# A change to a kernel

A Trainium2 kernel in Tile. Each change is traced through the code before it is run; then its result is given, and at the end why.

## The inputs

From the reference program:

~~~python
D_MODEL = 1024
BATCH = 1
SEQ = 1024
DEPTH = 2
N_MIXERS = 2
EXPAND = 2
BRANCH_WIDTH = EXPAND * D_MODEL
MEM_HEADS = 4
MEM_HEAD_DIM = 128
MEM_WIDTH = MEM_HEADS * MEM_HEAD_DIM
MIX_WIDTH = BRANCH_WIDTH - MEM_WIDTH
MEM_TOKENS = 256
DA_QK_DIM = 64
DA_V_DIM = 2 * DA_QK_DIM
DA_HEADS = MIX_WIDTH // DA_V_DIM
Q_BLOCK = 128
ROPE_THETA = 10000.0
POOL_WINDOWS = (2, 4, 8, 16)
N_POOL_GROUPS = len(POOL_WINDOWS)
POOL_GROUP_WIDTH = MIX_WIDTH // N_POOL_GROUPS
N_ATTN_LAYERS = (DEPTH + 1) // 2
N_POOL_LAYERS = DEPTH // 2
ATTN_IN_WIDTH = 3 * MIX_WIDTH + MEM_WIDTH + BRANCH_WIDTH
POOL_IN_WIDTH = MIX_WIDTH + MEM_WIDTH + BRANCH_WIDTH
POS_OFFSET_MAX = 1024
EPS = 1e-6
kernel_name = 'hybrid_diffattn_multiscale_pool_memcross'
_drawn_inputs = setup_inputs
def setup_inputs(seed: int = 0) -> dict:
    key = jax.random.key(seed)
    ks = jax.random.split(key, 16)
    f32 = jnp.float32
    x = jax.random.normal(ks[0], (BATCH, SEQ, D_MODEL), f32)
    mem = jax.random.normal(ks[1], (BATCH, MEM_TOKENS, D_MODEL), f32)
    offsets = jax.random.randint(ks[2], (BATCH, 1), 0, POS_OFFSET_MAX, dtype=jnp.int32)
    positions = (offsets + jnp.arange(SEQ, dtype=jnp.int32)[None, :]).astype(jnp.int32)
    ln_g = 1.0 + 0.02 * jax.random.normal(ks[3], (DEPTH, D_MODEL), f32)
    attn_w_in = jax.random.normal(ks[4], (N_ATTN_LAYERS, D_MODEL, ATTN_IN_WIDTH), f32) * D_MODEL ** -0.5
    attn_lambda = 0.1 * jax.random.normal(ks[5], (N_ATTN_LAYERS, 4, DA_QK_DIM), f32)
    attn_subln_g = 1.0 + 0.02 * jax.random.normal(ks[6], (N_ATTN_LAYERS, DA_V_DIM), f32)
    pool_w_in = jax.random.normal(ks[7], (N_POOL_LAYERS, D_MODEL, POOL_IN_WIDTH), f32) * D_MODEL ** -0.5
    pool_w_group = jax.random.normal(ks[8], (N_POOL_LAYERS, N_POOL_GROUPS, POOL_GROUP_WIDTH, POOL_GROUP_WIDTH), f32) * POOL_GROUP_WIDTH ** -0.5
    pool_scale = 1.0 + 0.02 * jax.random.normal(ks[9], (N_POOL_LAYERS, MIX_WIDTH), f32)
    mem_norm_g = 1.0 + 0.02 * jax.random.normal(ks[10], (D_MODEL,), f32)
    mem_w_kv = jax.random.normal(ks[11], (DEPTH, D_MODEL, 2 * MEM_WIDTH), f32) * D_MODEL ** -0.5
    w_out = jax.random.normal(ks[12], (DEPTH, BRANCH_WIDTH, D_MODEL), f32) * BRANCH_WIDTH ** -0.5
    final_g = 1.0 + 0.02 * jax.random.normal(ks[13], (D_MODEL,), f32)
    return {'x': x, 'mem': mem, 'positions': positions, 'ln_g': ln_g,
            'attn_w_in': attn_w_in, 'attn_lambda': attn_lambda, 'attn_subln_g': attn_subln_g,
            'pool_w_in': pool_w_in, 'pool_w_group': pool_w_group, 'pool_scale': pool_scale,
            'mem_norm_g': mem_norm_g, 'mem_w_kv': mem_w_kv, 'w_out': w_out, 'final_g': final_g}
def setup_inputs(seed=0):
    import zlib
    import numpy as np
    out = dict(_drawn_inputs(seed))
    spreads = {}
    factors = {'ln_g': 2.925,
     'attn_subln_g': 6.533,
     'pool_scale': 7.1,
     'mem_norm_g': 8.0,
     'final_g': 2.74}
    for name, (base, spread) in spreads.items():
        noise = np.random.default_rng([zlib.crc32(name.encode()), seed]).standard_normal(out[name].shape)
        drawn = base * np.exp(spread * noise) if base else spread * noise
        out[name] = __import__('jax').numpy.asarray(drawn.astype(out[name].dtype))
    for name, factor in factors.items():
        out[name] = (out[name] * factor).astype(out[name].dtype)
    return out
~~~

## The kernel

This version passes the check below. Parts that the changes do not touch are left out, as marked.

~~~python
import math
from contextlib import ExitStack
import numpy as np
import concourse.bacc as bacc
import concourse.bass as bass
import concourse.tile as tile
from concourse import mybir
from concourse.bass_utils import run_bass_kernel_spmd
F32 = mybir.dt.float32
F32R = mybir.dt.float32r
BF16 = mybir.dt.bfloat16
I32 = mybir.dt.int32
# ... lines 13 to 17 left out
P = 128
D = 1024
S = 1024
KT = D // P
HALF = 512
NH = 12
MH = 4
# ... lines 25 to 42 left out
class Trunk:
# ... lines 44 to 47 left out
    def build(self):
# ... lines 49 to 58 left out
        with ExitStack() as ctx:
            self.const = ctx.enter_context(tc.tile_pool(name="const", bufs=1))
            self.wpool = ctx.enter_context(tc.tile_pool(name="weights", bufs=2))
            self.hpool = ctx.enter_context(tc.tile_pool(name="hidden", bufs=1))
            self.ps = ctx.enter_context(tc.tile_pool(name="psum", bufs=1, space=PSUM))
# ... lines 64 to 73 left out
    def pj(self, name):
        return self.ps.tile([P, HALF], F32, tag="pj", bufs=2, name=name)
    def tb(self, name):
        return self.ps.tile([P, HALF], F32, tag="t", bufs=2, name=name)
    def sb(self, name):
# ... lines 79 to 82 left out
        wf = self.wpool.tile([P, D], F32, tag="wf", name=f"wf_{name}")
# ... lines 84 to 87 left out
    def load_split(self, wf, name, cols=D, dve=0, parts=1):
        nc = self.nc
        wh = self.wpool.tile([P, D], F32R, tag="wh", name=f"wh_{name}")
# ... lines 91 to 103 left out
    def step(self, n):
        self.owed += n
        while self.owed >= 1:
            self.owed -= 1
            self.count += 1
            if next(self.stream, None) is None:
# ... lines 110 to 113 left out
    def mark(self, name):
        def run(w):
            self.marks.add(name)
            yield True
        self.jobs.append((lambda: None, run))
        self.between(lambda: None)
    def between(self, fn):
# ... lines 121 to 123 left out
        self.jobs.append((lambda: None, run))
    def drain(self, name):
        while name not in self.marks:
            if next(self.stream, None) is None:
# ... lines 128 to 138 left out
    def projection(self, src, name, evac, halves=(1, 0)):
        def run(w):
            for half in halves:
                yield from self.project(w, half, name, evac, self.sb if name == "v0" else None)
        self.jobs.append((lambda: self.load_w(src, name), run))
    def projection_pair(self, specs, first, second):
        held = []
        def load(src, name):
            w = self.load_w(src, name)
            held.append(w)
# ... lines 149 to 157 left out
        for (src, name, _), run in zip(specs, (run_first, run_second)):
            self.jobs.append((lambda src=src, name=name: load(src, name), run))
    def project(self, w, half, name, evac, bank=None):
        wh, wl = w
        out = (bank or self.pj)(f"{name}{half}")
# ... lines 163 to 171 left out
    def rsqrt_small(self, pool, ms, n, tag, rest=None):
        x = pool.tile([P, n], F32, tag=f"rsx{tag}", name=f"rsx{tag}")
        self.nc.vector.tensor_scalar(x, ms if rest is None else rest, EPS, None, op0=ALU.add)
        if rest is not None:
            self.nc.vector.tensor_tensor(x, x, ms, op=ALU.add)
        return self.newton(pool, x, n, tag)
    def newton(self, pool, x, n, tag):
# ... lines 179 to 181 left out
        nc.vector.tensor_scalar(
            yi, x.bitcast(I32), -0.5, 1597463007.0, op0=ALU.mult, op1=ALU.add
        )
        y = yi.bitcast(F32)
        for _ in range(3):
            nc.vector.tensor_tensor(u, x, y, op=ALU.mult)
            nc.vector.scalar_tensor_tensor(u, u, -0.5, y, op0=ALU.mult, op1=ALU.mult)
            nc.vector.scalar_tensor_tensor(y, u, 1.5, y, op0=ALU.add, op1=ALU.mult)
        return y
    def mean_square(self, sqs, ones, n, name, bank=None):
        nc = self.nc
        out = (bank or self.tb)(name)
        for j in range(n):
            for i, sq in enumerate(sqs):
                nc.tensor.matmul(
                    out[:, j : j + 1], sq[:, j * P : (j + 1) * P], ones,
                    start=(i == 0), stop=(i == len(sqs) - 1),
                )
        return out[:, :n]
    def diagonals(self, pool, r, n, tag, eng=None):
        nc = self.nc
        eng = eng or nc.gpsimd
        rh = pool.tile([P, n], F32R, tag=f"bh{tag}", name=f"bh{tag}")
        rl = pool.tile([P, n], F32, tag=f"bl{tag}", name=f"bl{tag}")
        nc.vector.tensor_copy(rh, r)
        nc.vector.tensor_tensor(rl, r, rh.bitcast(F32), op=ALU.subtract)
        idb = self.ident.unsqueeze(1).to_broadcast([P, n, P])
        ds = []
        for part in (rh.bitcast(F32), rl):
            d = pool.tile([P, n, P], F32R, tag=f"bd{tag}", bufs=2, name=f"bd{tag}")
            eng.tensor_tensor(
                d, idb, part.unsqueeze(2).to_broadcast([P, n, P]), op=ALU.mult
            )
            ds.append(d)
        return ds
    def spread(self, ds, n, name):
        out = self.tb(name)[:, : n * P]
        for i, d in enumerate(ds):
            self.nc.tensor.matmul(
                out, self.ones_r, d.rearrange("p a b -> p (a b)"), start=(i == 0), stop=(i == 1)
            )
        return out
    def broadcast(self, pool, r, n, tag, eng=None):
        return self.spread(self.diagonals(pool, r, n, tag, eng), n, f"bc{tag}")
    def setup(self):
        nc, tc, a, const = self.nc, self.tc, self.a, self.const
        self.coef = const.tile([P, 2], F32, name="coef")
        cst = const.tile([P, 130 + PAD], F32, name="cst")
        nc.scalar.dma_start(cst, a["cst"])
        self.cst = cst
        self.ident = cst[:, 0:P]
        self.rcnt = cst[:, 130 : 130 + PAD]
        g = const.tile([P, 45], F32, name="gains")
        nc.sync.dma_start(g, a["gains"])
        self.ln_g = [g[:, 0:8], g[:, 8:16]]
        self.mem_g, self.final_g = g[:, 16:24], g[:, 24:32]
        self.subln = const.tile([P, 1], F32, name="subln")
        nc.vector.tensor_scalar(
            self.subln, g[:, 32:33], 0.5 * (1.0 - LAMBDA_INIT), None, op0=ALU.mult
        )
        self.pscale = const.tile([P, NH], F32, name="pscale")
        nc.vector.tensor_scalar(self.pscale, g[:, 33:45], 0.5, None, op0=ALU.mult)
        self.ones_r = const.tile([P, P], F32R, name="ones_r")
        nc.scalar.activation(self.ones_r, self.ident, AF.Copy, scale=0.0, bias=1.0)
        self.inv_d = const.tile([P, 1], F32, name="inv_d")
        nc.vector.memset(self.inv_d, 1.0 / D)
        nc.scalar.activation(self.coef[:, 0:1], self.inv_d, AF.Sin)
        self.inv_v = const.tile([P, 1], F32, name="inv_v")
        nc.vector.memset(self.inv_v, 1.0 / P)
        self.z_dram = [
            [self.dram.tile([P, S], F32, name=f"z_{l}_{t}") for t in range(16)] for l in range(2)
        ]
        self.h_dram = [self.dram.tile([P, S], F32, name=f"h_{d}") for d in range(KT)]
        self.mq_dram = [
            [self.dram.tile([P, S], F32, name=f"mq_{l}_{h}") for h in range(MH)]
            for l in range(2)
        ]
        self.rs_dram = [self.dram.tile([8, P], F32, name=f"rs_{h}") for h in range(NH)]
        self.trig_dram = self.dram.tile([4, 32, 2, S // 4], F32, name="trig_all")
        self.mk_dram = [
            [self.dram.tile([P, MEM], F32, name=f"mk_{l}_{h}") for h in range(MH)]
            for l in range(2)
        ]
        self.mv_dram = [
            [self.dram.tile([P, HALF], F32, name=f"mv_{l}_{m}") for m in range(2)]
            for l in range(2)
        ]
    def prologue(self, pool):
        nc, a = self.nc, self.a
        xs = {}
        raw = []
        sums = [[], []]
        w = {}
        held = []
        def load_x(half, c):
            x = pool.tile([P, 2, HALF], F32, tag="eb", bufs=5, name=f"xf{half}{c}")
            nc.sync.dma_start(x, a["x"][half, :, 2 * c : 2 * c + 2, :])
            xs[half, 2 * c], xs[half, 2 * c + 1] = x[:, 0, :], x[:, 1, :]
        def hidden(half, ks):
            for d in ks:
                self.new_hidden(half, d, xs[half, d], self.ln_g[0])
                self.accumulate_square(
                    pool, xs[half, d], sums[half], d, f"x{half}{d}",
                    (("sq", 2), ("og", 3), ("es", 4)), alone=half == 1, by=None if half else (None, nc.vector)[d % 2],
                    add=nc.vector if d > 3 else None,
                )
        def project(which, half, bank):
            def evac(half, out):
                fn = (self.query_evac, self.key_evac)[which]
                held.append((half, lambda: fn(0, self.qkv[0][which])(half, out)))
            for _ in self.project(w[which], half, f"{'qk'[which]}0", evac, bank):
                pass
        def spread(half):
            self.keep_spread(half)
            cols = slice(half * HALF, (half + 1) * HALF)
            c, s, r = (t[:, cols] for t in (self.cosr, self.sinr, self.rsb))
            nc.vector.tensor_tensor(c, c, r, op=ALU.mult)
            nc.vector.scalar_tensor_tensor(
                s, s, self.cst[:, C_SGN : C_SGN + 1], r, op0=ALU.mult, op1=ALU.mult
            )
            for h, fn in held:
                if h == half:
                    fn()
        load_x(1, 0)
        raw.append(self.load_dma(a["w_in0"][NH], "k0", parts=2))
        for c in range(1, 4):
            load_x(1, c)
        raw.append(self.load_dma(a["w_in0"][0], "q0"))
        self.rope_tables(pool)
        hidden(1, [0])
        w[1] = self.load_split(raw[0], "k0", dve=320, parts=2)
        hidden(1, range(1, 8))
        w[0] = self.load_split(raw[1], "q0", dve=640)
        for c in range(4):
            load_x(0, c)
        project(1, 1, self.sb)
        self.row_means(pool, sums[1], 1)
        hidden(0, range(8))
        project(0, 1, self.sb)
        project(1, 0, self.pj)
        spread(1)
        self.row_means(pool, sums[0], 0)
        project(0, 0, self.pj)
        spread(0)
        self.lambda_full(pool)
        self.count = 4 * KT
    def memory_jobs(self, l):
        nc, a = self.nc, self.a
        def load(src, name):
            wf = self.kpool.tile([P, D], F32, tag="wf", bufs=4, name=f"wf_{name}")
            nc.sync.dma_start(wf, src)
            return self.load_split(wf, name, dve=640)
        def key(h):
            def run(w):
                wh, wl = w
                out = self.pj(f"mk{l}{h}")[:, :MEM]
                for k in range(KT):
                    c = slice(k * P, (k + 1) * P)
                    self.mm3(
                        out, wh[:, c], wl[:, c], self.mh[k], self.ml[k], k == 0, k == KT - 1
                    )
                    if k % 2:
                        yield True
                kf = self.kpool.tile([P, MEM], F32, tag="mkf", bufs=2, name=f"mkf{l}{h}")
                nc.vector.tensor_tensor(kf, out, self.rsmb, op=ALU.mult)
                nc.sync.dma_start(self.mk_dram[l][h], kf)
            self.jobs.append((lambda: load(a["w_mk"][l, h], f"mk{l}{h}"), run))
        outs = []
        def value(kk):
            def run(w):
                wh, wl = w
                if kk == 0:
                    outs.extend((self.sb if l == 0 else self.pj)(f"mv{l}{m}") for m in range(2))
                for m in range(2):
                    for k2 in range(2):
                        k = 2 * kk + k2
                        c = slice(k2 * HALF, (k2 + 1) * HALF)
                        t = slice(m * P, (m + 1) * P)
                        self.mm3(
                            outs[m], self.mh[k][:, t], self.ml[k][:, t], wh[:, c], wl[:, c],
                            k == 0, k == KT - 1,
                        )
                        yield True
                if kk == 3:
                    for m in range(2):
                        vf = self.kpool.tile([P, HALF], F32, tag="mvf", bufs=2, name=f"mvf{l}{m}")
                        nc.scalar.activation(vf, outs[m], AF.Copy, scale=self.rsm[:, m : m + 1])
                        nc.sync.dma_start(self.mv_dram[l][m], vf)
            self.jobs.append((lambda: load(a["w_mv"][l, kk], f"mv{l}{kk}"), run))
        return key, value
    def load_memory(self):
# ... lines 373 to 378 left out
        for k in range(KT):
# ... lines 380 to 386 left out
            self.mh.append(h)
            self.ml.append(l)
# ... lines 389 to 392 left out
        while n > 1:
            n //= 2
            nc.vector.tensor_tensor(mf[:, :n], mf[:, :n], mf[:, n : 2 * n], op=ALU.add)
# ... lines 396 to 413 left out
    def accumulate_square(self, pool, x, sums, d, name, tags, alone=False, by=None, add=None):
        nc = self.nc
        alone = alone and d == KT - 1
        tag, bufs = tags[0] if d == 0 else tags[1] if alone else tags[2]
        t = pool.tile([P, HALF], F32, tag=tag, bufs=bufs, name=f"ssq{name}")
        if by:
            by.tensor_tensor(t, x, x, op=ALU.mult)
        else:
            nc.scalar.activation(t, x, AF.Square)
        if d == 0 or alone:
            sums.append(t)
        else:
            (add or nc.gpsimd).tensor_tensor(sums[0], sums[0], t, op=ALU.add)
    def row_means(self, pool, sums, half, rest=None):
        ms = self.mean_square(sums, self.inv_d, 4, f"ms_h{half}", self.tb if rest is None else self.pj)
# ... lines 429 to 438 left out
    def keep_spread(self, half, out=None):
        out = self.rsb[:, half * HALF : (half + 1) * HALF] if out is None else out
        self.nc.scalar.copy(out, self.row_spread(half))
        return out
    def rope_tables(self, sp):
# ... lines 444 to 454 left out
        nc.vector.tensor_scalar(n, ang, INV2PI, MAGIC, op0=ALU.mult, op1=ALU.add)
        nc.vector.tensor_scalar(n, n, -MAGIC, None, op0=ALU.add)
        for part, x, out in ((C1, ang, ang), (C2, ang, ang), (C3, ang, s)):
            nc.vector.scalar_tensor_tensor(out, n, -part, x, op0=ALU.mult, op1=ALU.add)
        nc.vector.tensor_scalar(n, s, 0.5 * math.pi, -2.0 * math.pi, op0=ALU.is_gt, op1=ALU.mult)
        nc.vector.scalar_tensor_tensor(c, s, 0.5 * math.pi, n, op0=ALU.add, op1=ALU.add)
# ... lines 461 to 469 left out
    def lambda_full(self, sp):
# ... lines 471 to 475 left out
        prod = sp.tile([P, HALF], F32, tag="sq", bufs=2, name="lam_prod")[:, :128].rearrange(
# ... lines 477 to 479 left out
        sums = self.const.tile([P, 2], F32, name="lam_sums")
        nc.vector.reduce_sum(sums, prod, axis=AX)
        nc.scalar.activation(sums, sums, AF.Exp)
        nc.vector.memset(self.coef[:, 0:1], 1.0)
        nc.vector.tensor_tensor(self.coef[:, 1:2], sums[:, 1:2], sums[:, 0:1], op=ALU.subtract)
        nc.vector.tensor_scalar(
            self.coef[:, 1:2], self.coef[:, 1:2], -LAMBDA_INIT, None, op0=ALU.add
        )
    def gate_evac(self, get, box, name):
        nc = self.nc
        def evac(half, out):
# ... lines 491 to 496 left out
            nc.vector.scalar_tensor_tensor(t, th, 1.0, t, op0=ALU.add, op1=ALU.mult)
            box[half] = t
        return evac
    def store_z(self, layer, t, half, z, eng=None):
# ... lines 501 to 516 left out
        t = pool.tile([P, 2, HALF], F32R, tag="mq", bufs=bufs, name=f"mq{layer}{m}{half}")
# ... lines 518 to 534 left out
    def mem_scores(self, pool, nm, q, kv, bufs):
# ... lines 536 to 538 left out
        for b in range(2):
            t = self.sb(f"ms{nm}{b}").rearrange("p (a m) -> p a m", a=2)
            for i in range(2):
# ... lines 542 to 545 left out
                sc.append(t[:, i, :])
# ... lines 547 to 567 left out
        wh = pool.tile([P, HALF], F32R, tag="wth", bufs=2, name=f"mwh{nm}{j}")
        wl = pool.tile([P, HALF], F32R, tag="wtl", bufs=2, name=f"mwl{nm}{j}")
        nc.scalar.copy(wh, t)
        nc.vector.tensor_tensor(wl, t, wh.bitcast(F32), op=ALU.subtract)
# ... lines 572 to 574 left out
        wh, wl = w
# ... lines 576 to 579 left out
    def mem_units(self, pool, layer, gates, starts, bufs=2):
# ... lines 581 to 591 left out
        live = {}
        def unit(m, half, at):
# ... lines 594 to 596 left out
            def apply(j):
# ... lines 598 to 601 left out
                if j == 1:
                    z = pool.tile([P, HALF], F32, tag="z", bufs=2, name=f"mz{nm}")
                    nc.vector.tensor_tensor(z, o, gates[m][half], op=ALU.mult)
                    self.store_z(layer, NH + m, half, z)
            def first():
                live[nm] = scores(m, half)
            if half and m < 2:
                events.append((at - 18, lambda: load(m)))
            events.append((at - 9, first))
            for lag, fn, j in ((0, turn, 0), (1, turn, 1), (4, apply, 0), (6, apply, 1)):
                events.append((at + lag, lambda fn=fn, j=j: fn(j)))
        for (m, half), at in zip(units, starts):
# ... lines 614 to 616 left out
    def play(self, events, until=None):
        while events and (until is None or events[0][0] < until):
# ... lines 619 to 621 left out
    def rotary(self, pool, half, out, name, scale=1.0):
# ... lines 623 to 633 left out
        nc.vector.tensor_tensor(f, f, rot, op=ALU.add)
# ... lines 635 to 665 left out
    def value_evac(self, h, box):
        nc = self.nc
        def evac(half, out):
# ... lines 669 to 682 left out
            self.turns.append((self.count + 4, turn))
        return evac
    def scores(self, pool, h, i, q, k, st):
        nc = self.nc
        n = (i + 1) * P
        half, off = divmod(i * P, HALF)
        qs = slice(off, off + P)
        size, tag = (S, "eb") if n > HALF else (HALF, "es")
        es = [
# ... lines 692 to 694 left out
        for kh in range(2 if n > HALF else 1):
            lo, hi = kh * HALF, min(n, (kh + 1) * HALF)
            w = slice(0, max(hi - lo, 256))
            sc = [self.sb(f"s{h}{i}{m}{kh}") for m in range(2)]
# ... lines 699 to 704 left out
            for m in range(2):
                nc.vector.tensor_tensor_reduce(
                    out=es[m][:, lo:hi], in0=sc[m][:, : hi - lo],
                    in1=self.mask[:, S - n + lo : S - n + hi],
                    scale=1.0, scalar=least[m], op0=ALU.add, op1=ALU.min,
# ... lines 710 to 713 left out
        for m in range(2):
            nc.scalar.activation(
                es[m][:, :n], es[m][:, :n], AF.Exp, bias=least[m], scale=-1.0,
                accum_out=st[:, 2, m : m + 1],
            )
        return es
    def combine(self, i, es, st):
# ... lines 721 to 723 left out
        nc.gpsimd.tensor_scalar(
            es[1][:, :n], es[1][:, :n], st[:, 3, 1:2], self.coef[:, 1:2],
            op0=ALU.mult, op1=ALU.mult,
        )
        nc.vector.scalar_tensor_tensor(
            es[0][:, :n], es[0][:, :n], st[:, 3, 0:1], es[1][:, :n], op0=ALU.mult, op1=ALU.add
# ... lines 730 to 734 left out
        wh = pool.tile([P, HALF], F32R, tag="wth", bufs=2, name=f"wth{nm}")
# ... lines 736 to 755 left out
    def apply_weights(self, p, jj, w, v, o):
        nc = self.nc
        wh, wl = w
        out = o[:, (p % 2) * 256 : (p % 2) * 256 + 256]
        ops = []
        for s in range(2):
# ... lines 762 to 765 left out
            ops.append((vh[:, c], vl[:, c], wh[:, m], wl[:, m]))
# ... lines 767 to 772 left out
    def attend_post(self, pool, h, half, o, g):
        nc = self.nc
        nm = f"{h}{half}"
        sq = pool.tile([P, HALF], F32, tag="sq", bufs=2, name=f"sq{nm}")
        og = pool.tile([P, HALF], F32, tag="og", bufs=3, name=f"og{nm}")
        with self.tc.high_priority(offset=SOON):
            nc.scalar.activation(sq, o, AF.Square)
            nc.vector.scalar_tensor_tensor(og, o, self.subln, g, op0=ALU.mult, op1=ALU.mult)
        self.posts.append((half, sq, og))
# ... lines 782 to 784 left out
        def norm():
            t = self.tb(f"ms{nm}")[:, :8]
            for half, sq, _ in posts:
                for j in range(4):
                    c = 4 * half + j
                    nc.tensor.matmul(
                        t[:, c : c + 1], sq[:, j * P : (j + 1) * P], self.inv_v,
# ... lines 792 to 795 left out
        def turn(y):
# ... lines 797 to 802 left out
            for half, _, og in posts:
# ... lines 804 to 807 left out
                nc.gpsimd.tensor_tensor(z, z, og, op=ALU.mult)
                self.store_z(0, h, half, z)
        self.hooks.append((self.count + DUE, norm))
    def run_hooks(self):
        for kind in (self.hooks, self.turns):
            if kind and kind[0][0] <= self.count:
                kind.pop(0)[1]()
                self.step(1)
    def plan(self):
        a = self.a
        w0, w1 = a["w_in0"], a["w_in1"]
        self.qkv = [({}, {}, {}) for _ in range(NH)]
        self.gates = [[{} for _ in range(16)] for _ in range(2)]
        def qkv(h, which):
            fn = (self.query_evac, self.key_evac, self.value_evac)[which]
            name = f"{'qkv'[which]}{h}"
            self.projection(w0[which * NH + h], name, fn(h, self.qkv[h][which]))
        def gate0(t):
            get = (lambda: (self.apool, 1, "rot", 2)) if t < NH else mget
            self.projection(
                w0[3 * NH + MH + t], f"ga{t}", self.gate_evac(get, self.gates[0][t], f"a{t}")
            )
        def mq0(m):
            get = lambda: (self.apool, "qk", 2) if m < 3 else (self.mpool, "ld", 2)
            self.projection(w0[3 * NH + m], f"mq{m}", self.mem_query_evac(get, 0, m))
        def mget():
            return self.mpool, 2, "tanh", 1
        qkv(0, 2)
        for h in range(1, NH):
            qkv(h, 0)
            qkv(h, 1)
            gate0(h - 1)
            qkv(h, 2)
        mq0(0)
        mq0(1)
        gate0(NH - 1)
        mq0(2)
        self.mark("attn")
        keys, values = zip(*(self.memory_jobs(l) for l in range(2)))
        gate0(NH)
        mq0(3)
        gate0(NH + 1)
        for h in range(MH):
            keys[0](h)
        for kk in range(4):
            values[0](kk)
        for h in range(MH):
            keys[1](h)
        gate0(NH + 2)
        for kk in range(4):
            values[1](kk)
        self.mark("memory")
        gate0(NH + 3)
        self.mark("mem0")
        means0, spread0 = self.out_jobs(0)
        self.plan_mixing(means0, spread0)
        means, spread = self.out_jobs(1)
        self.between(lambda: means(0))
        self.between(lambda: spread(0))
        self.mark("out1")
    def plan_mixing(self, means0, spread0):
        w1 = self.a["w_in1"]
        self.X = {}
        self.entries = []
        self.ready = 0
        def mq1(m):
            return w1[NH + m], f"pmq{m}", self.mem_query_keep(m)
        def gate1(t):
            return w1[NH + MH + t], f"pga{t}", self.gate_keep(t)
        def u1(t):
            return w1[t], f"u{t}", self.pooled_keep(t)
        firsts = [self.pair(mq1(m), gate1(NH + m), m < 2) for m in range(MH)]
        lead = self.pair(u1(0), u1(1))
        lead["home"] = lambda: (self.epool, "p1", 1)
        for p in firsts + [lead]:
            p["early"] = (1, 2)
        for i, p in enumerate(firsts):
            self.product(p, 1)
            if i == 0:
                self.between(lambda: means0(0))
            if i == 1:
                self.between(lambda: spread0(0))
            self.product(p, 2)
        self.mark("out0")
        self.product(lead, 1, self.sb)
        self.product(lead, 2)
        for p in firsts:
            for n in (6, 7, 5, 4, 3):
                self.product(p, n, self.sb if n == 6 and p is firsts[0] else None)
        self.pooled = {}
        self.banks = {}
        def pairs(a, b):
            p = self.pair(a, b)
            for n in (1, 6, 2, 7, 5, 4, 3):
                self.product(p, n)
        for gi in range(4):
            t = 3 * gi
            if gi == 0:
                for n in (6, 7, 5, 4, 3):
                    self.product(lead, n)
                self.mark("mem1")
            else:
                pairs(u1(t), u1(t + 1))
            pairs(gate1(t), u1(t + 2))
            self.group(gi, 1)
            pairs(gate1(t + 1), gate1(t + 2))
            self.group(gi, 0)
            self.group(gi, 2)
    def pair(self, first, second, vector=False):
        return {"specs": (first, second), "early": (), "vector": vector}
    def entry(self, prep, run, fetch=lambda: None):
        n = len(self.entries)
        self.entries.append((prep, fetch))
        boxes = {}
        def load():
            while self.ready < min(n + 4, len(self.entries)):
                i = self.ready
                self.ready += 1
                for j in range(i, min(i + 4, len(self.entries))):
                    self.entries[j][1]()
                pool, tag = (
                    (self.wpool, "wh"), (self.wpool, "wl"), (self.spool, "wb")
                )[i // 2 % 3]
                box = pool.tile(
                    [P, 2, HALF], F32R, tag=tag, **({"bufs": 2} if tag == "wb" else {}),
                    name=f"box{i}",
                )
                self.entries[i][0](box)
                self.box[i] = box
            return self.box.pop(n)
        self.jobs.append((load, run))
    def split_box(self, box, f, n, by):
        self.nc.scalar.copy(box[:, 0, :n], f)
        by.tensor_tensor(box[:, 1, :n], f, box[:, 0, :n].bitcast(F32), op=ALU.subtract)
    def raw(self, src, name, cols=D):
        self.nraw += 1
        if self.nraw % 3 == 0:
            w = self.spool.tile([P, D], F32, tag="wx", name=f"wx_{name}")
        else:
            w = self.wpool.tile([P, D], F32, tag="wf", name=f"wf_{name}")
        self.nc.sync.dma_start(w[:, :cols], src)
        return w
    def product(self, p, n, bank=None):
        nc = self.nc
        (src0, name0, evac0), (src1, name1, evac1) = p["specs"]
        nm = f"{name0}_{name1}"
        k0, k1 = slice(0, HALF), slice(HALF, D)
        early = n in p["early"]
        def fetch():
            if early:
                if "a0" not in p:
                    p["a0"] = self.raw(src0, f"{nm}e")
            elif "b" not in p:
                p["a"], p["b"] = self.raw(src0, f"{nm}a"), self.raw(src1, f"{nm}b")
        def prep(box):
            a, b = (p["a0"], None) if early else (p["a"], p["b"])
            if n == 6:
                for x in ("s1", "s2"):
                    p[x] = self.spool.tile([P, HALF], F32, tag="ss", bufs=3, name=f"{x}{nm}")
                nc.vector.tensor_tensor(p["s1"], b[:, k0], b[:, k1], op=ALU.add)
                nc.vector.tensor_tensor(p["s2"], p["s1"], a[:, k0], op=ALU.subtract)
            if n == 7:
                nc.vector.tensor_tensor(a[:, k0], a[:, k0], b[:, k0], op=ALU.subtract)
            if n == 3:
                nc.vector.tensor_tensor(p["s2"], a[:, k1], p["s2"], op=ALU.subtract)
            f = {1: lambda: a[:, k0], 2: lambda: a[:, k1], 3: lambda: p["s2"], 4: lambda: b[:, k1],
                 5: lambda: p["s1"], 6: lambda: p["s2"], 7: lambda: a[:, k0]}[n]()
            by = nc.vector if n in (6, 3, 5) or p["vector"] or early else nc.gpsimd
            self.split_box(box, f, HALF, by)
        def run(box):
            block = {1: "11", 2: "21", 3: "22", 4: "t4", 5: "t1", 6: "t2", 7: "t3"}[n]
            life = {1: "x", 2: "x", 6: "y", 7: "z", 4: "z", 5: "v", 3: "v"}[n]
            start = n in (1, 6, 7, 5)
            if start:
                p[life] = (bank or self.pj)(f"{nm}{life}")
# ... lines 983 to 1014 left out
    def land(self, t, bank, more):
        with self.tc.high_priority(offset=SOON):
            if more is None:
                self.nc.scalar.copy(t, bank)
            else:
                self.nc.vector.tensor_tensor(t, bank, more, op=ALU.add)
    def mem_query_keep(self, m):
        def evac(half, bank, more):
            f = self.epool.tile([P, HALF], F32, tag="ev", bufs=6, name=f"mqf1{m}{half}")
            self.land(f, bank, more)
            self.nc.sync.dma_start(self.mq_dram[1][m][:, half * HALF : (half + 1) * HALF], f)
        return evac
    def gate_keep(self, t):
        nc = self.nc
        def evac(half, bank, more):
            pool, bufs = (self.mpool, 2) if t >= NH else (self.xpool, 3)
            g = pool.tile([P, HALF], F32, tag=f"gate{half}", bufs=bufs, name=f"gap{t}{half}")
            th = pool.tile([P, HALF], F32, tag="tanh", name=f"tanhp{t}{half}")
            if more is not None:
                self.land(g, bank, more)
            x = bank if more is None else g
            nc.scalar.activation(th, x, AF.Tanh, scale=0.5)
            nc.vector.scalar_tensor_tensor(g, th, 1.0, x, op0=ALU.add, op1=ALU.mult)
            self.gates[1][t][half] = g
        return evac
    def slot(self, j, name, dtype=F32R):
# ... lines 1041 to 1044 left out
    def split_block(self, name, i, f, hi, lo, by):
# ... lines 1046 to 1048 left out
        by.tensor_tensor(l, f, h.bitcast(F32), op=ALU.subtract)
# ... lines 1050 to 1059 left out
        return range(KT) if half else [d for i in range(4) for d in (i, 4 + i)]
# ... lines 1061 to 1066 left out
    def blocks_second(self, bc):
# ... lines 1068 to 1083 left out
        sums = {
# ... lines 1085 to 1088 left out
        slots = {
            "t2": (16, 2, 17, 2), "t3": (24, 2, 25, 2), "t1": (48, 2, 49, 2), "t4": (44, 1, 40, 1),
            "22": (32, 1, 36, 1),
        }
# ... lines 1093 to 1095 left out
        with self.tc.manual_schedule(engines={mybir.EngineType.PE, mybir.EngineType.DVE}):
            scale(0)
            for i in range(4):
                if i < 3:
                    scale(i + 1)
                sums["t1"](i)
                if i:
                    split("t2", i - 1)
                else:
                    sums["t3"](0)
                sums["t2"](i)
            sums["t3"](1)
            split("t2", 3)
            for i in range(4):
                if i < 2:
                    sums["t3"](i + 2)
                split("t3", i)
            for i in range(4):
                split("t1", i)
                sums["t4"](i)
# ... lines 1116 to 1119 left out
    def attention_layer(self):
# ... lines 1121 to 1123 left out
        with tc.tile_pool(name="attn", bufs=1, reuse_waits="tile") as pool:
# ... lines 1125 to 1140 left out
            def score_block(h, i):
                q, k, _ = self.qkv[h]
                st = pool.tile([P, 4, 2], F32, tag="st", bufs=4, name=f"st{h}{i}")
                es = self.scores(pool, h, i, q, k, st)
                self.combine(i, es, st)
                ready[h, i] = es[0]
# ... lines 1147 to 1157 left out
            groups = [(h, p, jj) for h in range(NH) for p, jj in order]
# ... lines 1159 to 1166 left out
            for k, (h, p, jj) in enumerate(groups):
                g = k % len(order)
                per_step = (64.0 if h + 1 < NH else 40.0) / len(order)
                if o is None:
                    o = self.ps.tile([P, HALF], F32, tag="o", name=f"o{h}{p}")
                turn(k + 1)
                todo = [x for x in ahead.get(g, ()) if h + x[0] < NH]
# ... lines 1174 to 1179 left out
                if jj == p and p in (2, 0):
                    self.step(1)
                    half = p // 2
                    self.attend_post(pool, h, half, o, self.gates[0][h][half])
# ... lines 1184 to 1191 left out
    def pooled_keep(self, t):
# ... lines 1193 to 1195 left out
        def evac(half, bank, more):
# ... lines 1197 to 1200 left out
            self.land(u[:, PAD + half * HALF : PAD + (half + 1) * HALF], bank, more)
# ... lines 1202 to 1204 left out
            if self.late is None:
                pooled(u)
            else:
                self.late.append(lambda: pooled(u))
        def pooled(u):
            pool = self.xpool
            s, sh, base = u, 1, 0
            while sh < win:
                nxt = pool.tile([P, PAD + S], F32, tag="ws", bufs=2, name=f"ws{t}_{sh}")
                base += sh
                n = PAD + S - base
                (nc.gpsimd if sh == 1 else nc.vector).tensor_tensor(
                    nxt[:, base:], s[:, base:], s[:, base - sh : base - sh + n], op=ALU.add
                )
                s, sh = nxt, sh * 2
            f = pool.tile([P, PAD + S], F32, tag="ws", bufs=2, name=f"pool{t}")[:, :S]
            nc.vector.scalar_tensor_tensor(
                f, s[:, PAD:], 1.0 / win, u[:, PAD:], op0=ALU.mult, op1=ALU.subtract
            )
            e = pool.tile([P, PAD], F32, tag="edge", bufs=2, name=f"edge{t}")
            b = win - 1
            nc.vector.tensor_tensor(e[:, :b], s[:, PAD : PAD + b], self.rcnt[:, :b], op=ALU.mult)
            nc.vector.tensor_tensor(f[:, :b], e[:, :b], u[:, PAD : PAD + b], op=ALU.subtract)
            ph = pool.tile([P, S], F32R, tag="ph", bufs=2, name=f"ph{t}")
            pl = pool.tile([P, S], F32R, tag="pl", bufs=2, name=f"pl{t}")
            nc.scalar.copy(ph, f)
            nc.vector.tensor_tensor(pl, f, ph.bitcast(F32), op=ALU.subtract)
            self.pooled[t] = (ph, pl)
        return evac
    def group(self, gi, c):
        nc = self.nc
        first = c == 1
        src = {}
        def fetch():
            if not src:
                src["w"] = self.raw(self.a["w_group"][3 * gi + c], f"grp{gi}{c}", cols=3 * P)
        def prep(box):
            self.split_box(box, src["w"][:, : 3 * P], 3 * P, nc.gpsimd)
        def run(box):
            ph, pl = self.pooled[3 * gi + c]
            if first:
                kinds = (self.tb, self.tb, self.sb, self.sb, self.sb)
                banks = [kind(f"grp{gi}{i}") for i, kind in enumerate(kinds)]
                banks.append(self.ps.tile([P, HALF], F32, tag="o", name=f"grp{gi}5"))
                self.banks[gi] = banks
            for dt in range(3):
                for half in (1, 0):
                    out = self.banks[gi][2 * dt + half]
                    k = slice(dt * P, (dt + 1) * P)
                    cols = slice(half * HALF, (half + 1) * HALF)
                    self.mm3(
                        out, box[:, 0, k], box[:, 1, k], ph[:, cols], pl[:, cols], first, c == 2
                    )
                    if c == 2:
                        t = 3 * gi + dt
                        pool, tag, bufs = (
                            (self.epool, "ev", 6) if gi == 3 else (self.xpool, "z", 2)
                        )
                        z = pool.tile([P, HALF], F32, tag=tag, bufs=bufs, name=f"pz{t}{half}")
                        nc.vector.scalar_tensor_tensor(
                            z, out, self.pscale[:, t : t + 1], self.gates[1][t][half],
                            op0=ALU.mult, op1=ALU.mult,
                        )
                        self.store_z(1, t, half, z, nc.scalar if gi == 3 else nc.sync)
                    yield True
        self.entry(prep, run, fetch)
    def pool(self, name):
        return self.tc.tile_pool(name=name, bufs=1, reuse_waits="tile")
    def memory_layer(self):
        with self.pool("memx") as self.mpool:
            base = self.count
            units = self.mem_units(
                self.mpool, 0, self.gates[0][NH:], [100, 105, 111, 116, 122, 128, 134, 140]
            )
            units = [(base + 41, self.mem_means), (base + 47, self.mem_spread)] + units
            with self.pool("memory") as self.kpool:
                self.load_memory()
                self.play(units, base + 128)
                self.drain("memory")
            self.play(units)
            self.drain("mem0")
    def other_layers(self):
        self.nraw = 0
        self.box = {}
        self.hid = {}
        self.late = []
        with self.pool("blocks") as self.h2pool, self.pool("boxes") as self.spool:
            with self.pool("ev") as self.epool:
                with self.pool("out0") as self.opool:
                    self.drain("out0")
                with self.pool("u") as self.upool:
                    with self.pool("mem1") as self.mpool:
                        units = self.mem_units(
                            self.mpool, 1, self.gates[1][NH:], [30, 47, 39, 70, 63, 92, 85, 106],
                            bufs=1,
                        )
                        self.play(units)
                    with self.pool("mix") as self.xpool:
                        for fn in self.late:
                            fn()
                        self.late = None
                        self.drain("mix")
        with self.pool("out1") as self.opool:
            self.drain("out1")
    def out_jobs(self, layer):
        nc, a = self.nc, self.a
        rounds = [(0, 3), (3, 3), (6, 2)]
        korder = list(range(16)) if layer == 0 else list(range(12, 16)) + list(range(12))
        ssum = {}
        hs = {}
        kept = {}
        nf, nz = ((4, 6), (4, 20))[layer]
        def banks_of(r, half):
            nm = f"{layer}{half}"
            if r == 0:
                out = [self.pj(f"oa{nm}{i}") for i in range(2)]
                return out + [self.ps.tile([P, HALF], F32, tag="o", name=f"oa{nm}2")]
            return [(self.sb, self.tb)[r - 1](f"o{'bc'[r - 1]}{nm}{i}") for i in range(rounds[r][1])]
        def operand(half, r, t):
            if (half, t) in kept:
                return kept[half, t]
            nm = f"{layer}{half}{r}{t}"
            if layer == 1 and half == 1 and r == 0 and t in korder[:4]:
                zf = self.epool.tile([P, HALF], F32, tag="ev", bufs=6, name=f"zf{nm}")
                pool, tag = ((self.upool, "u"), (self.xpool, "ws"))[t % 2]
                z = pool.tile([P, 2, HALF], F32R, tag=tag, bufs=2, name=f"zr{nm}")
            else:
                zf = self.opool.tile([P, HALF], F32, tag="zf", bufs=nf, name=f"zf{nm}")
                z = self.opool.tile([P, 2, HALF], F32R, tag="zr", bufs=nz, name=f"zr{nm}")
                if layer == 1:
                    kept[half, t] = z
            nc.sync.dma_start(zf, self.z_dram[layer][t][:, half * HALF : (half + 1) * HALF])
            nc.scalar.copy(z[:, 0, :], zf)
            nc.vector.tensor_tensor(
                z[:, 1, :], zf, z[:, 0, :].bitcast(F32), op=ALU.subtract
            )
            return z
        def chunk(half, r, kk):
            cols = slice(half * HALF, (half + 1) * HALF)
            d0, nd = rounds[r]
            nk = 8 // nd
            final = layer == 1 and half == 0 and r == 2 and kk == 3
            def load():
                src = a["w_out2"][layer, kk] if r == 2 else a["w_out3"][layer, 8 * r + kk]
                n = nk * nd * P
                w = self.load_w(src, f"o{layer}{half}{r}{kk}", n, dve=5 * n // 8)
                return w, [operand(half, r, korder[kk * nk + k2]) for k2 in range(nk)]
            def run(got):
                (wh, wl), zs = got
                if kk == 0:
                    hs["banks"] = banks_of(r, half)
                pairs = [(k2, i) for k2 in range(nk) for i in range(nd)]
                if final:
                    pairs = [(k2, i) for i in range(nd) for k2 in range(nk)]
                for k2, i in pairs:
                    if final and (k2, i) == pairs[-1]:
                        hs["rest"] = self.mean_square(ssum[0], self.inv_d, 4, "ms_rest")
                    c = slice((k2 * nd + i) * P, (k2 * nd + i + 1) * P)
                    first = kk == 0 and k2 == 0
                    last = kk == 16 // nk - 1 and k2 == nk - 1
                    self.mm3(
                        hs["banks"][i], wh[:, c], wl[:, c], zs[k2][:, 0, :], zs[k2][:, 1, :],
                        first, last,
                    )
                    if last:
                        finish(half, d0 + i, hs["banks"][i])
                    yield True
            self.jobs.append((load, run))
        def finish(half, d, bank):
            pool = self.opool
            cols = slice(half * HALF, (half + 1) * HALF)
            nm = f"{layer}{half}{d}"
            if d == 0:
                ssum[half] = []
            r = pool.tile([P, HALF], F32, tag="res", bufs=2 + layer, name=f"res{nm}")
            if layer == 0:
                nc.sync.dma_start(r, a["x"][half, :, d, :])
# ... lines 1382 to 1389 left out
            nc.vector.tensor_tensor(h, bank, r, op=ALU.add)
            last = half == 0 and d > 4
            self.accumulate_square(
                pool, h, ssum[half], d, nm, (("ssum", 1), ("ssum_", 1), ("sqt", 2)),
                alone=layer == 1 and half == 0,
                add=nc.vector if last else None,
# ... lines 1396 to 1404 left out
        def spread(half):
# ... lines 1406 to 1414 left out
            if half:
                bc = self.opool.tile([P, HALF], F32, tag="bc", name="bcf")
                eng, by = nc.gpsimd, self.keep_spread(half, bc)
            else:
                eng, by = nc.vector, self.row_spread(half)
            for d in range(KT):
                g = hs[half, d]
                eng.tensor_tensor(g, g, by, op=ALU.mult)
                (nc.sync, nc.scalar)[d % 2].dma_start(a["out"][d * P : (d + 1) * P, cols], g)
        for half in (1, 0):
# ... lines 1425 to 1434 left out
def kernel(**inputs):
# ... lines 1436 to 1448 left out
    gains += [rows(f["final_g"], KT), rows(f["attn_subln_g"][0], 1), rows(f["pool_scale"][0], NH)]
# ... lines 1450 to 1459 left out
    wo = np.stack([wo[0], np.concatenate([wo[1, NH:], wo[1, :NH]])])
# ... lines 1461 to 1493 left out
~~~

## The check

Each version is built for the chip and then run in the instruction-level simulator with its race detector on. The run must end, and the outputs must be finite and agree with the reference within bounds. A version can fail by a data race, a semaphore race, a deadlock, NaN or inf, wrong values, a read of memory that it has not written, or a refusal by the build. The simulator fills memory that was never written with NaN and refuses most reads of bytes that still belong to an earlier tile. Tile gives a tile its slot at its first write; tiles of one tag take their slots in the order in which the code first writes them, while other ready work may be reordered; a deadlock over slots is found when the kernel is built. The race detector takes semaphore waits and drains, with what follows from them, as order. Queue order serves between TensorE's matmuls and transposes, except in the row-tile case below; on another engine it does not order a compute instruction's write after an earlier compute instruction's read, whatever the distance. It also counts as data races, when nothing orders them, two engines on one PSUM bank and 32-partition quadrant, reads included; two matmuls from different row tiles of one tiling mode into one bank and quadrant; and two Pool instructions in which different Q7 cores both read or both write the same 16 partitions, the cores being counted from each operand's start partition. A wait on an engine's compute instruction covers its earlier compute instructions. Most reads of SBUF or PSUM bytes last written under another tensor's name are refused, padding included.

## Change 1, to the kernel above

~~~diff
--- before.py
+++ after.py
@@ -891,9 +891,12 @@
         self.mark("out0")
         self.product(lead, 1, self.sb)
         self.product(lead, 2)
-        for p in firsts:
+        for n in (6, 7, 5, 4, 3):
+            for p, bank in zip(firsts[:2], (self.pj, self.sb)):
+                self.product(p, n, bank)
+        for p in firsts[2:]:
             for n in (6, 7, 5, 4, 3):
-                self.product(p, n, self.sb if n == 6 and p is firsts[0] else None)
+                self.product(p, n)
         self.pooled = {}
         self.banks = {}
         def pairs(a, b):
@@ -1295,7 +1298,7 @@
                 with self.pool("u") as self.upool:
                     with self.pool("mem1") as self.mpool:
                         units = self.mem_units(
-                            self.mpool, 1, self.gates[1][NH:], [30, 47, 39, 70, 63, 92, 85, 106],
+                            self.mpool, 1, self.gates[1][NH:], [42, 62, 52, 76, 70, 94, 86, 106],
                             bufs=1,
                         )
                         self.play(units)
~~~

### Trace

1. The diff, in order.
   - Hunk 1: for `firsts[:2]` the products 6, 7, 5, 4, 3 alternate between the two pairs. Pair 0 starts its banks in `pj`, pair 1 in `sb`. `firsts[2:]` keep their order, in `pj`. Touched, among others: tags `ss`, `wf`/`wx`, the boxes `wh`/`wl`/`wb`, PSUM `pj` and `sb`.
   - Hunk 2: new start counts for seven of the eight layer-1 memory units.

2. Entry numbers. The four `firsts` give early entries 0 to 7, lead gives 8 and 9. Now 10=p0-6, 11=p1-6, 12=p0-7, 13=p1-7, 14=p0-5, 15=p1-5, 16=p0-4, 17=p1-4, 18=p0-3, 19=p1-3. By `i // 2 % 3`: 10, 11 are wb; 12, 13 wh; 14, 15 wl; 16, 17 wb; 18, 19 wh. Two slots per tag are printed for wb and wpool.

3. Does tag `ss`, with `bufs=3`, block? First writes run p0.s1, p0.s2, p1.s1, p1.s2. The fourth needs a release. p0.s1 is last read by the split of p0-5 into box 14. Box 14 is wl, after boxes 8 and 9, which only lead's matmuls hold. That split reads p0.s1 alone and needs neither box 11 nor p1.s2. It can be scheduled ahead of the blocked write, since it is other ready work and no first write in `ss`. No cycle here, though the order relies on reordering.

4. Raw weights. `self.nraw % 3 == 0` chooses `wx` (one slot). Early loads are 1 to 5 (four firsts and lead). Then p0.a=6 in wx, p0.b=7 in wf, p1.a=8 in wf, p1.b=9 in wx. Four raw tiles meet three slots: can p1.b ever load? It waits for p0.a. The accessors of p0.a are its DMA, the p0.s2 subtraction, the n=7 in-place subtraction, the split into box 12, and the n=3 line `p["s2"], a[:, k1], p["s2"]`.
   That last line is traced at entry 18 but writes p0.s2, already in its slot, not box 18. It waits for the split of box 10, which reads p0.s2. Box 10 needs entry 4 or 5 released, and box 12 needs 6 or 7 released, all early matmuls. None needs p1.b. So p0.a is freed and p1.b follows.

5. The wf side: 7 and 8 take the slots of raws 4 and 5, read by early entries only. Raw 10 (pair 2's a) waits for p0.b or p1.a. p0.b is read by p0-4 into box 16, which follows box 11 in wb; box 11 follows p1.b, available by step 4. The chain ends.

6. Boxes at the far end: box 16 needs box 10 or 11 released by matmuls; box 18 needs 12 or 13, and 12 goes with p0-7. Middle and last trips have the same form.

7. PSUM. `start = n in (1, 6, 7, 5)`, so in the changed loop `bank` is used only for y, z, v. Pair 0 holds z and v in `pj` (2 slots), as pairs 1 to 3 did before. Pair 1 holds z and v in `sb`. `group` opens three `sb` banks together, so at least three exist. Lead's x precedes them.

8. `mem_scores` takes two `sb` tiles. Taking four counts per product, p1-5 covers 28 to 32 and the first scores come at 42-9=33. b=0 gets the third bank; b=1 waits for p1.z. p1-4 (36 to 40) opens no new bank and can pass the waiting score. Its evacuation writes gate tiles; two pairs meet `bufs=2` per half tag. So z is released.

9. Are the unit times early enough for `gates[m][half]`? p0-4 ends near 36, p0-3 near 44, p1 near 48. The first unit applies its gate at 42+6=48; the second in time at 52+6=58. Total work is unchanged, so pair 2 ends near 68 and pair 3 near 88, while the late starts move later or stay. Loads at 42-18=24 and 52-18=34 remain in order, the second now after the scores at 33. The order of the `first` events is the former one: 33, 43, 53, 61, 67, 77, 85, 97. The exact yields and the unit order are left out.

10. The evacuation and partial-sum lines of `run` are left out. A partial-sum tag with one slot would make pair 1 wait for pair 0.

11. Values: each pair keeps its own `p` dictionary and its order 6, 7, 5, 4, 3, so in-place subtractions see the same operands. Operands and shapes keep their kinds.

12. Forecast: the version should pass. The riskiest access is p1.b in the single `wx` slot; the line closing it is the n=3 subtraction, which frees p0.a without touching a box. What remains is a slot deadlock through the hidden lines.

Verdict before the run: it passes the check (chance of passing: 66 in 100).

### Result

The version deadlocked.

~~~text
DeadlockException: Deadlock detected!
Tile u2_13429 (needed by I-13430, InstMemset from kernel.py::1202) is waiting for a slot of tag 'u' of pool 'u' (bufs=2); all of that tag's slots are held by u0_12280, u1_13237.
Tile mq111_12530 (needed by I-12532, InstTensorCopy from kernel.py::519) is waiting for a slot of tag 'mq' of pool 'mem1' (bufs=1); all of that tag's slots are held by mq101_12421.
Tile wx_u0_u1b_12722 (needed by I-12723, InstDMACopy from kernel.py::951) is waiting for a slot of tag 'wx' of pool 'boxes' (bufs=1); all of that tag's slots are held by wx_pmq3_pga15a_12495.
Tile box22_12499 (needed by I-12500, InstTensorCopy from kernel.py::943) is waiting for a slot of tag 'wb' of pool 'boxes' (bufs=2); all of that tag's slots are held by box16_12319, box17_12341.
Tile box24_12596 (needed by I-12598, InstTensorCopy from kernel.py::943) is waiting for a slot of tag 'wh' of pool 'weights' (bufs=2); all of that tag's slots are held by box18_12366, box19_12388.
Tile ms1011_12434 (needed by I-12435, InstMatmult from kernel.py::101) is waiting for a slot of tag 's' of pool 'psum' (bufs=3); all of that tag's slots are held by ms1010_12426, pmq1_pga13v_12392, pmq1_pga13z_12344.
Tile wf_u0_u1a_12720 (needed by I-12721, InstDMACopy from kernel.py::951) is waiting for a slot of tag 'wf' of pool 'weights' (bufs=2); all of that tag's slots are held by wf_pmq2_pga14b_12339, wf_pmq3_pga15b_12497.
Tile s2pmq3_pga15_12626 (needed by I-12628, InstTensorTensor from kernel.py::971) is waiting for a slot of tag 'ss' of pool 'boxes' (bufs=3); all of that tag's slots are held by s1pmq2_pga14_12411, s1pmq3_pga15_12625, s2pmq2_pga14_12412.
If the tiles on a line above must be live at the same time, raise bufs= for their tag or give some of them another tag.
  line 1493, in kernel: with tile.TileContext(nc, schedule_with_timeline_sim=True) as tc:
~~~

## Trying a fix

Tag `s` has three banks: `pmq1_pga13z`, `pmq1_pga13v` and `ms1010` hold them, and `ms1011` waits. Counting four steps per product after `out0`, products 4 of pairs 0 and 1 occupy 32 to 40, but hunk 2 puts the first scores at 42-9=33. Step 8 let p1-4 pass that matmul. The message speaks against this: no TensorE instruction but I-12435 is listed, and boxes 16 to 19 stay unused, so likely no later matmul passes it. A repair must put both score banks after p1-4. Moving times keeps the interleaving. A second slip sits there: unit (0,0) frees its gate at 62+6=68, while pair 2, likely needing that slot after product 5, writes `v` again from 64. Both times must move.

~~~diff
--- before.py
+++ after.py
@@ -1299,5 +1299,5 @@
                     with self.pool("mem1") as self.mpool:
                         units = self.mem_units(
-                            self.mpool, 1, self.gates[1][NH:], [42, 62, 52, 76, 70, 94, 86, 106],
+                            self.mpool, 1, self.gates[1][NH:], [50, 55, 62, 69, 76, 83, 91, 106],
                             bufs=1,
                         )
~~~

The first scores now come at 41, after p1-4, and need only the two `s` banks beside p1.v. Unit (0,0) reads its query at 46, after p0-3 at 44, and frees its gate at 61, before 64; unit (1,0) frees its own at 75, before 84. Units of one head now follow each other, as layer 0 likely has it. The risk is the hidden memory tags under `bufs=1`, with starts only five counts apart, and an offset of the counts. Passing seems likelier than not. Chance of passing: 68 in 100.

The patched version passed the check.

The run confirms that the new start times end the deadlock with pair 0 and pair 1 still interleaved; the patched version was not run on a chip. It cures the fault and replaces all seven start times that hunk 2 had changed. "A repair must" is too strong: pair 1's bank choice in the `zip` line is another place. "stay unused" says more than "held". The matmul order and the second slip are guesses at left-out lines, the slip never tested alone.

## Why change 1 failed

A tile waiting for a slot cannot be written until a holder's last use is ordered, so that use must not have to follow the waiting write. The two lines `tag="t", bufs=2` and `tag="pj", bufs=2` do not help: `mem_scores` asks `self.sb` for both tiles. Before the change only pair 0's y used that tag among `firsts`, at counts 8 to 12, and the first scores came at 30-9=21.

On a chip. The build stops while the instructions are being ordered, so no program exists and nothing reaches a chip.

The trace in hindsight. Step 8 reached the place and closed it wrongly: that p1-4 "can pass the waiting score" was assumed. Other ready work may be reordered, but that does not promise that this matmul will be. In code order z opens at 20, v at 28 and both score tiles at 33, before p1-4 at 36: four live tiles. Step 7 settled for "at least three exist", which left no spare.

Step 9 judged the start times by gate readiness and by the order of the loads and `first` events. It did not set each score against the opening and finishing of pair 1's banks, nor each gate's release against the pair that next wants its slot.

Step 12 called p1.b in `wx` the riskiest access, but the message shows pair 3's raw tile in that slot, so p1.b had been loaded and released. The patched version moves the first scores to 41, after p1-4, and passes.

To carry over. When interleaved accumulations move to a PSUM tag that another user opens in multiples, list first writes and last uses in code order and count the live tiles against `bufs`. Do not close an excess by assuming that later matmuls will be scheduled ahead of the waiting one.
